# A change to a kernel

A Trainium2 kernel in raw Bass. Each change is traced through the code before it is run; then its result is given, and at the end why.

## The inputs

From the reference program:

~~~python
D_MODEL = 1024
BATCH = 1
SEQ = 2048
DEPTH = 1
ATTN_HEADS = 8
ATTN_KV_HEADS = 2
ATTN_HEAD_DIM = 64
ATTN_GROUP = ATTN_HEADS // ATTN_KV_HEADS
WINDOW = 128
ATTN_BLOCK = 128
ROT_DIM = ATTN_HEAD_DIM // 4
ROPE_THETA = 500000.0
ATTN_Q_WIDTH = ATTN_HEADS * ATTN_HEAD_DIM
ATTN_KV_WIDTH = ATTN_KV_HEADS * ATTN_HEAD_DIM
DN_HEADS = 4
DN_KEY_DIM = 128
DN_VAL_DIM = 128
DN_CONV = 4
DN_CHUNK = 64
DN_K_WIDTH = DN_HEADS * DN_KEY_DIM
DN_V_WIDTH = DN_HEADS * DN_VAL_DIM
DN_CONV_DIM = 2 * DN_K_WIDTH + DN_V_WIDTH
MIX_WIDTH = ATTN_Q_WIDTH + DN_V_WIDTH
FFN_HIDDEN = ((-(-8 * D_MODEL // 3) + 255) // 256) * 256
NORM_EPS = 1e-6
IN_SPLIT_SIZES = (ATTN_Q_WIDTH, ATTN_KV_WIDTH, ATTN_KV_WIDTH, DN_CONV_DIM,
                  DN_HEADS, DN_HEADS, DN_V_WIDTH, D_MODEL, D_MODEL)
IN_WIDTH = sum(IN_SPLIT_SIZES)
kernel_name = "hybrid_swa_sink_gdn_swiglu_adaln"
F32 = jnp.float32
_drawn_inputs = setup_inputs
def setup_inputs(seed: int = 0) -> dict:
    key = jax.random.key(seed)
    ks = jax.random.split(key, 24)
    D = D_MODEL
    def nrm(k, shape, fan_in):
        return jax.random.normal(k, shape, F32) * (fan_in ** -0.5)
    def gain(k, shape):
        return 1.0 + 0.02 * jax.random.normal(k, shape, F32)
    x = jax.random.normal(ks[0], (BATCH, SEQ, D), F32)
    c = jax.random.normal(ks[1], (BATCH, D), F32)
    offset = jax.random.randint(ks[2], (BATCH, 1), 0, 4096, dtype=jnp.int32)
    positions = offset + jnp.arange(SEQ, dtype=jnp.int32)[None, :]
    dt = jnp.exp(jax.random.uniform(ks[13], (DEPTH, DN_HEADS), F32,
                                    jnp.log(0.001), jnp.log(0.1)))
    return {
        "x": x,
        "c": c,
        "positions": positions,
        "ada_w": nrm(ks[3], (DEPTH, D, 6 * D), D),
        "ada_b": 0.01 * jax.random.normal(ks[4], (DEPTH, 6 * D), F32),
        "norm1_g": gain(ks[5], (DEPTH, D)),
        "w_in": nrm(ks[6], (DEPTH, D, IN_WIDTH), D),
        "conv_w": nrm(ks[7], (DEPTH, DN_CONV, 1, DN_CONV_DIM), DN_CONV),
        "q_norm_g": gain(ks[8], (DEPTH, ATTN_HEAD_DIM)),
        "k_norm_g": gain(ks[9], (DEPTH, ATTN_HEAD_DIM)),
        "sinks": 0.5 * jax.random.normal(ks[10], (DEPTH, ATTN_HEADS), F32),
        "a_log": jnp.log(jax.random.uniform(ks[11], (DEPTH, DN_HEADS), F32, 1.0, 16.0)),
        "dt_bias": dt + jnp.log(-jnp.expm1(-dt)),
        "dn_norm_g": gain(ks[12], (DEPTH, DN_VAL_DIM)),
        "w_branch": nrm(ks[14], (DEPTH, MIX_WIDTH, D), ATTN_Q_WIDTH),
        "w_out": nrm(ks[15], (DEPTH, D, D), D),
        "norm2_g": gain(ks[16], (DEPTH, D)),
        "w_gate_up": nrm(ks[17], (DEPTH, D, 2 * FFN_HIDDEN), D),
        "w_down": nrm(ks[18], (DEPTH, FFN_HIDDEN, D), FFN_HIDDEN),
    }
def setup_inputs(seed=0):
    import zlib
    import numpy as np
    out = dict(_drawn_inputs(seed))
    spreads = {}
    factors = {'ada_b': 3.852,
     'norm1_g': 6.297,
     'q_norm_g': 36.043,
     'k_norm_g': 33.046,
     'sinks': 200.0,
     'dn_norm_g': 22.564,
     'norm2_g': 15.323}
    for name, (base, spread) in spreads.items():
        noise = np.random.default_rng([zlib.crc32(name.encode()), seed]).standard_normal(out[name].shape)
        drawn = base * np.exp(spread * noise) if base else spread * noise
        out[name] = __import__('jax').numpy.asarray(drawn.astype(out[name].dtype))
    for name, factor in factors.items():
        out[name] = (out[name] * factor).astype(out[name].dtype)
    return out
~~~

## The kernel

This version passes the check below. Parts that the changes do not touch are left out, as marked.

~~~python
import concourse.bass as bass
from concourse import mybir
import numpy as np
P = 128
D = 1024
SEQ = 2048
HEADS, KV_HEADS, HEAD_DIM = 8, 2, 64
GROUP = HEADS // KV_HEADS
ROT = HEAD_DIM // 4
THETA = 500000.0
DN_HEADS, DN_DIM, TAPS = 4, 128, 4
FFN = 2816
EPS = 1e-6
KD = D // P
BLK = 512
NB = SEQ // BLK
NT = BLK // P
# ... lines 18 to 20 left out
NFT = FFN // P
NPAIR = NFT // 2
HALO = TAPS - 1
PAIRS = tuple(i + GROUP * a for i in range(GROUP) for a in range(KV_HEADS))
BASE = 32
NBASE = P // BASE
NC = NT * DN_HEADS
GROUPS = P // 32
GCK = 32 + NC
# ... lines 30 to 38 left out
U_BRANCH = U_GATE + 2 * KD
U_OUT = U_BRANCH + KD
U_PER = U_OUT + 8
RING = 3
assert U_PER % RING == 0
UW = 1024
# ... lines 45 to 49 left out
J_BRANCH = J_GATE + 2 * KD
J_OUT = J_BRANCH + 2 * KD
J_PER = J_OUT + 8
# ... lines 53 to 86 left out
    for _, kind in UNITS:
# ... lines 88 to 97 left out
ADA_ROWS = (0, 1, 2, 3)
# ... lines 99 to 112 left out
GATE_ORDER = gate_order()
GATE_AT = {step: n for n, step in enumerate(GATE_ORDER)}
N_GATE = len(GATE_ORDER)
# ... lines 116 to 118 left out
N_STEPS = N_GATE + N_DOWN_STEPS
assert N_GATE == 7 * NFT and N_STEPS == 231
SUMMED = [p in (3, 5, 6, 7) for _, p in GATE_ORDER] + [p in (3, 6, 7) for p, _ in DOWN_ORDER]
N_SUMS = sum(SUMMED)
PARTS, W_AHEAD, T_RING = 6, 3, 5
HIDDEN_AT = {1: 0, 2: 1, 3: 2, 5: 3, 6: 4, 7: 5, 4: 6}
FW = 512
def sums_upto(n):
    return sum(SUMMED[:n + 1])
# ... lines 128 to 142 left out
class Signal:
    def __init__(self, sem, per, before=0):
        self.sem, self.per, self.before = sem, per, before
    def at(self, b, n):
        return b * self.per + (self.before + n)
def layer_program(nc, x, cond, pos, ada_w, ada_bc, g1, g2, qkg, sinks, a_log, dt_bias, conv_w,
# ... lines 149 to 154 left out
    def at(name, shape, dt, offset):
        t = nc.alloc_sbuf_tensor_at(name, shape, dt, offset=offset)
        return t, offset + -(-int(np.prod(shape[1:])) * size[dt] // 32) * 32
# ... lines 158 to 204 left out
    w_sa0, _ = at("w_sa0", [P, FW], fp32, top[0] - 2048)
    gc_full, o = at("gc_full", [GCK, DN_HEADS, P], fp32, top[0] - 6144)
    gc_diag, _ = at("gc_diag", [GCK, DN_HEADS, P], fp32r, o)
# ... lines 208 to 224 left out
    t_sq, _ = at("t_sq", [P, 2 * DN_HEADS, P], fp32, place_s)
# ... lines 226 to 235 left out
    tmp_c, _ = at("tmp_c", [NBASE * NC, BASE * BASE // 4], fp32, o)
    inv_c, _ = at("inv_c", [NBASE * NC, BASE, BASE], fp32, zone5 + 18432)
    acc = [at(f"conv_acc{k}", [P, BLK], fp32, place_t + 2048 * k)[0] for k in range(2)]
    ba_sb, _ = at("ba_sb", [P, BLK], fp32, place_d)
    xs, o = at("xs", [P, KD, BLK], fp32, zone5)
    spill, _ = at("spill", [P, 8, BLK], fp32, zone5)
# ... lines 242 to 251 left out
    WQ = NPAIR * FW * 4
    wq = [at(f"wq{q}", [P, NPAIR, FW], fp32, zone1 + q * WQ)[0] for q in range(4)]
# ... lines 254 to 265 left out
    sd, o = at("sd", [P, NPAIR, FW], fp32, zone5)
    sd_tmp = []
    for k in range(3):
        t, o = at(f"sd_tmp{k}", [P, FW], fp32, o)
        sd_tmp.append(t)
    assert o <= top[0]
    td_raw = [at(f"td_raw{k}", [P, BLK], fp32, start + 2048 * k)[0] for k in range(6)]
# ... lines 273 to 278 stand in the diff
    gtm = sb("gtm", [P, P])
    ones = sb("ones", [P, P])
    ident_r = sb("ident_r", [P, P], fp32r)
    w_ba = sb("w_ba", [P, KD, 32])
    gather8 = sb("gather8", [P, 2 * DN_HEADS])
# ... lines 284 to 325 left out
    w_sa1 = sb("w_sa1", [P, FW])
# ... lines 327 to 331 left out
    turn, o = at("turn", [P, NPOS, ROT // 2], fp32, o)
    ang_r, o = at("ang_r", [P, NPOS, ROT // 2], fp32, o)
    park_nt, park_at, park_kd, park_vr, image_t, image_u = [
# ... lines 335 to 340 stand in the diff
    def slot(b, u):
        return (b * U_PER + u) % RING
    def bank(j):
# ... lines 344 to 368 left out
    def sig(name, per, before=0):
        return Signal(nc.alloc_semaphore(name), per, before)
    w_loaded = [nc.alloc_semaphore(f"w_loaded{s}") for s in range(RING)]
# ... lines 372 to 383 left out
    def part_slot(b, n):
        r = n + W_AHEAD
        return 2 * ((U_PER * (b + 1) + r // 2 - 1) % RING) + r % 2
# ... lines 387 to 405 left out
    w_ready = sig("w_ready", U_PER, RING)
    full = sig("full", J_PER, J_PER)
# ... lines 408 to 412 left out
    n_added, n_stat, n_ms, n_pow, n_spread = [
        nc.alloc_semaphore(f"n_{s}") for s in ("added", "stat", "ms", "pow", "spread")]
# ... lines 415 to 423 left out
        sig(s, NT) for s in ("at_squared", "at_ssq", "at_rstd", "qk_ready", "qk_turned", "qT_ready")]
# ... lines 425 to 429 left out
        sig(s, NT) for s in ("tok_turned", "d_sq", "d_ssq", "d_root", "vr_ready", "kd_ready", "masked", "gram", "decays",
                             "f_ready", "q_decayed")]
# ... lines 432 to 439 left out
        sig(s, NT) for s in ("x_prod", "x_ready", "y_prod", "t_merged", "ks_prod", "r_ready", "x2_prod", "x2_ready",
                             "up_prod", "u_merged")]
    z_prod, v_ready, kv_prod, s_ready = (sig("z_prod", NT), sig("v_ready", NT), sig("kv_prod", NT), sig("s_ready", NT, 1))
    o_sq, o_ssq, o_rstd, o_ready, o_turned, dn_saved = [
        sig(s, NT) for s in ("o_sq", "o_ssq", "o_rstd", "o_ready", "o_turned", "dn_saved")]
    oT_high, oT_ready = sig("oT_high", 2), sig("oT_ready", 2)
    gate_open, mg_full, mg_high, mg_ready = [sig(s, KD) for s in ("gate_open", "mg_full", "mg_high", "mg_ready")]
    p_sum, p_high, p_ready, p_used = (sig("p_sum", N_SUMS), sig("p_high", N_STEPS), sig("p_ready", N_STEPS),
                                      sig("p_used", N_STEPS))
    gate_acts, gate_sums = sig("gate_acts", len(ACT_TASKS)), sig("gate_sums", len(SUM_TASKS))
    spill_ready = sig("spill_ready", NPAIR)
    tk_raw, tp_raw, tk_high, tk_ready = sig("tk_raw", 8), sig("tp_raw", 8), sig("tk_high", 20), sig("tk_ready", 20)
# ... lines 452 to 459 stand in the diff
        nc.alloc_semaphore(s) for s in ("consts_in", "cond_in", "pool_set", "pos_in", "picks_set", "picks_summed", "w_ba_in")]
    ada_in = [nc.alloc_semaphore(f"ada_in{k}") for k in range(4)]
    c_silu, ada_rows, ada_kept, ada_done, ada_prod, ada_read, ang_done, sin_done, nea_exp = [
        nc.alloc_semaphore(s) for s in ("c_silu", "ada_rows", "ada_kept", "ada_done", "ada_prod", "ada_read", "ang_done",
                                        "sin_done", "nea_exp")]
# ... lines 465 to 469 left out
    wq_first = [Signal(ada_half[k], 16, 16) for k in range(3)]
    wq_in = {1: Signal(ada_half[3], 48, 16), 2: Signal(x_half, 48, 16), 3: Signal(pos_in, 48, 16)}
    xd_in = [Signal(ada_in[k], 16, (144, 144, 16, 16)[k]) for k in range(4)]
# ... lines 473 to 478 stand in the diff
    x_t = x.rearrange("b k p n -> b p k n")
    out_t = out.rearrange("b k p n -> b p k n")
    with nc.Block() as block:
        @block.sync
        def _(sp):
# ... lines 484 to 492 left out
            for s in (w_ready, full, half_done, silu_done, stored, s_ready):
                sp.sem_inc(s.sem, s.before)
# ... lines 495 to 503 left out
            def load_unit(b, u):
                sp.wait_ge(w_ready.sem, b * U_PER + (u + 1))
                s = slot(b, u)
                sp.dma_start(w_raw[s][:, :], wstream[UNITS[b * U_PER + u][0]]).then_inc(w_loaded[s], 16)
            def load_later(turn):
                former = [t for t in range(turn) if ADA_BUFFER[t] == ADA_BUFFER[turn]]
                if former and former[-1] in ADA_ROWS:
                    sp.wait_ge(ada_rows, ADA_ROWS.index(former[-1]) + 1)
                elif former:
                    sp.wait_ge(ada_done, ADA_SUMS.index(former[-1]) + 1)
                if turn in (8, 9):
                    sp.wait_ge(v_evac, emptied(0, J_OUT, "V"))
# ... lines 516 to 565 left out
            for b in range(NB):
                for u in range(U_PER):
# ... lines 568 to 583 left out
                    if u in (U_BRANCH - 1, U_BRANCH + 1, U_BRANCH + 2):
                        done = (u - U_BRANCH + 2) // 2
                        sp.wait_ge(z_prod.sem, z_prod.at(b, done + 1))
                        load_values(done + 1)
                        if done + 2 < NT:
                            load_key_part(done + 2)
                            load_images(done + 2)
                        sp.wait_ge(kv_prod.sem, kv_prod.at(b, done + 1))
                        load_products(done + 1)
                    if u == U_OUT + 5:
                        sp.wait_ge(full.sem, full.at(b, J_OUT))
# ... lines 595 to 598 left out
                    if u in (U_BRANCH + 3, U_BRANCH + 4):
# ... lines 600 to 604 left out
                        for k in (0, 2):
                            part = slice(4 * (u - U_BRANCH - 3) + k, 4 * (u - U_BRANCH - 3) + k + 2)
                            sp.dma_start(xs[:, part, :], source[:, part, :]).then_inc(x_loaded, 16)
                    if b == 0 and u == U_DN + 9:
                        clear_images()
                    if b == 2 and u < RING:
                        sp.wait_ge(t_ready.sem, t_ready.at(0, (73, 75, 77)[u]))
                    if b or u >= RING:
                        load_unit(b, u)
                if b % 2 == 0:
                    continue
# ... lines 616 to 637 stand in the diff
                        wq_in[q].sem if q else wq_first[k].sem, 16)
                def load_hidden(step):
                    p, kk = DOWN_ORDER[step]
                    place = HIDDEN_AT[p]
                    k = raw_slot(step)
                    sp.dma_start(td_raw[k][:, :], park_t[be][kk, :, place, :]).then_inc(t_loaded[k].sem, 16)
                def load_residual(k):
                    side, first = ((0, 0), (1, 0), (1, 4), (0, 4))[k]
                    part = slice(first, first + 4)
                    sp.dma_start(xd[:, side, part, :], park_x[b - 1 + side][:, part, :]).then_inc(xd_in[k].sem, 16)
                sp.wait_ge(p_used.sem, p_used.at(be, GATE_AT[NFT - 1, 1] + 1))
                load_down(0, 0)
                sp.wait_ge(p_ready.sem, p_ready.at(be, GATE_AT[NFT - 2, 4] + 1))
                for step in range(N_DOWN_STEPS):
                    if step == 0:
                        sp.wait_ge(spilled.sem, spilled.at(be, 16 * (NPAIR - 1)))
                    if step == 2:
                        sp.wait_ge(p_used.sem, p_used.at(be, GATE_AT[NFT - 1, 2] + 1))
                        load_down(0, 1)
                    if step == 3:
                        sp.wait_ge(p_ready.sem, p_ready.at(be, N_GATE))
                    if step == NPAIR - 1:
                        sp.wait_ge(spilled.sem, spilled.at(be, 16 * NPAIR))
# ... lines 661 to 665 left out
                    if step == 5:
                        sp.wait_ge(spill_ready.sem, spill_ready.at(be, NPAIR))
                        sp.dma_start(park_t[be][NPAIR - 1], spill[:, 0:7, :]).then_inc(spilled.sem, 16)
                        sp.wait_ge(p_used.sem, p_used.at(be, N_GATE))
# ... lines 670 to 677 left out
                    if step == 61 and b < LAST:
                        sp.wait_ge(p_ready.sem, p_ready.at(be, N_GATE + 55))
# ... lines 680 to 685 left out
        def _(pool):
# ... lines 687 to 709 left out
            def power(dst, src, width, ready, value, done):
                pool.wait_ge(ready.sem, value)
                pool.tensor_tensor(dst, src, minus_half[:, 0:width], ALU.pow).then_inc(done.sem, 1)
# ... lines 713 to 716 left out
            for b in range(NB):
# ... lines 718 to 726 left out
                    pool.wait_ge(exped.sem, exped.at(b, 2 * t + g + 1))
                    pool.tensor_tensor(a_sum, a_sum, minus_one[:, :], ALU.pow).then_inc(summed.sem, 1)
                def out_power(c):
# ... lines 730 to 735 stand in the diff
                    if p == 6:
                        last = pool.tensor_tensor(out, w_sa[i][:, :], gate[:, 0:FW], ALU.subtract)
                    elif p == 3:
                        pool.wait_ge(p_ready.sem, p_ready.at(be, GATE_AT[i, 5] + 1))
                        last = pool.tensor_tensor(out, gate[:, FW:], w_sb[i][:, :], ALU.subtract)
                    else:
                        pool.wait_ge(p_ready.sem, p_ready.at(be, GATE_AT[i, 6] + 1))
                        last = pool.tensor_tensor(out, gate[:, 0:FW], up[:, 0:FW], ALU.subtract)
# ... lines 744 to 752 stand in the diff
                    first_sum(b, 10)
                    first_sum(b, 11)
                    def third_tile(k):
# ... lines 756 to 783 left out
        def _(act):
# ... lines 785 to 790 left out
            act.activation(cs[:, :], cs[:, :], ACT.Silu).then_inc(c_silu, 1)
            def unit_used(b, u):
                g = b * U_PER + u
                if g >= 0:
                    which, n = LAST_USE[g]
                    signal = full if which == "full" else half_done
                    act.wait_ge(signal.sem, signal.at(0, n))
            def split(b, u):
# ... lines 799 to 801 left out
                act.wait_ge(w_loaded[s], 16 * ((b * U_PER + u) // RING + 1))
                unit_used(b, u - RING)
                if b == 2 and u < RING:
                    act.wait_ge(p_used.sem, p_used.at(0, (229, 231, 227)[u]))
# ... lines 806 to 817 left out
                act.activation(h_hi[:, k, :], source, ACT.Identity, bias=mod_b[:, mod, k:k + 1]).then_inc(n_high.sem, 1)
            def park_tiles(b, c):
                part = slice(2 * c, 2 * c + 2)
                act.wait_ge(x1_out.sem, x1_out.at(b, 2 * c + 2))
# ... lines 822 to 827 stand in the diff
                    act.wait_ge(p_used.sem, p_used.at(be, n - PARTS + 1))
                if n < N_GATE:
                    i, p = GATE_ORDER[n]
                    if (i, p) == (2, 1):
                        act.wait_ge(f_loaded[1].sem, f_loaded[1].at(be, 16))
                    elif p in (1, 4):
                        v = 2 * i + (p == 4)
                        act.wait_ge(f_loaded[v % 4].sem, f_loaded[v % 4].at(be, raw_loads(v)))
                else:
                    p, kk = DOWN_ORDER[n - N_GATE]
                    if p == 1:
                        if kk in (0, 2, 6):
                            act.wait_ge(wq_first[(0, 2, 6).index(kk)].sem, wq_first[(0, 2, 6).index(kk)].at(be, 16))
                    elif kk == 0 and p in (2, 4):
                        act.wait_ge(wq_in[1 if p == 2 else 3].sem, wq_in[1 if p == 2 else 3].at(be, 48))
# ... lines 843 to 848 stand in the diff
                if step < T_RING:
                    act.wait_ge(p_used.sem, p_used.at(be, GATE_AT[NFT - 1, 6 if step < 2 else 3] + 1))
                else:
                    act.wait_ge(p_used.sem, p_used.at(be, N_GATE + step - T_RING + 1))
                act.activation(td_hi[step % T_RING][:, :], td_raw[k][:, :], ACT.Copy).then_inc(t_high.sem, 1)
            def keep_product(be, i, p):
                k, kept, taken = {1: (0, "snap1", "c11"), 5: (1, "snap5", "c22"), 6: (2, "snap2", "c12")}[p]
                act.wait_ge(p_used.sem, p_used.at(be, GATE_AT[i, p] + 1))
# ... lines 857 to 882 left out
            def store_quarter(b, k):
                be = b // 2
                side, first, done = ((0, 0, 8), (1, 0, 24), (1, 4, 20), (0, 4, 28))[k]
                for c in range(2):
                    part = slice(first + 2 * c, first + 2 * c + 2)
                    act.wait_ge(d_evac.sem, d_evac.at(be, done - 2 + 2 * c))
                    act.dma_start(out_t[b - 1 + side, :, part, :], xd[:, side, part, :]).then_inc(out_stored[k].sem, 16)
# ... lines 890 to 892 left out
            act.wait_ge(picks_summed, 1)
            act.activation(rows_of[:, :, :], of_tile[0:GCK, 0, :].unsqueeze(2).to_broadcast([GCK, NT, P]), ACT.Copy
                           ).then_inc(picks_set, 1)
            def keep_rows(turn):
                act.wait_ge(ada_rows, ADA_ROWS.index(turn) + 1)
                if turn == 3:
                    act.wait_ge(ada_prod, 1)
                act.activation(ada_total(turn), ada_bank(turn), ACT.Copy).then_inc(ada_kept, 1)
# ... lines 901 to 922 left out
            def constants():
                act.wait_ge(consts_in, 16 * N_CONSTS)
                act.activation(nea[:, :], al[:, :], ACT.Exp).then_inc(nea_exp, 1)
            def channel_out(b, c):
                act.wait_ge(full.sem, full.at(b, (c + 1 if c < 2 else j_dn(c) + 1)))
                act.activation(qkv[:, c, HALO:], bank(j_dn(c)), ACT.Copy).then_inc(a_evac, 1)
            for b in range(NB):
# ... lines 930 to 933 left out
                act.wait_ge(full.sem, full.at(b, J_BOTH + 2))
# ... lines 935 to 970 left out
                def token_out(c):
                    j = J_AT + 2 * c
                    act.wait_ge(full.sem, full.at(b, j + 2))
                    act.activation(proj[:, :, c * 256:c * 256 + 256], pair(j), ACT.Copy).then_inc(a_evac, 2)
                def z_out(h):
                    act.wait_ge(full.sem, full.at(b, J_Z + h + 1))
# ... lines 977 to 1055 left out
                def gate_out(i):
                    act.wait_ge(full.sem, full.at(b, J_GATE + i + 1))
# ... lines 1058 to 1137 left out
                act.wait_ge(dn_saved.sem, dn_saved.at(b, NT))
# ... lines 1139 to 1151 left out
                split(b, U_OUT + 2)
                for i in range(8):
# ... lines 1154 to 1158 left out
                    if i < 5 or (b % 2 == 0 and i < 7):
                        split(b, U_OUT + i + 3)
                    elif b % 2 and i == 5:
                        high(b, 0)
                    elif b % 2 and i == 6:
                        high(b, 1)
                        high(b, 2)
                    for k in SCALE_AT.get(i, ()):
                        norm_high(N_NEXT[b], k)
# ... lines 1168 to 1173 stand in the diff
                    keep_product(be, i, 1)
                high(b, 6)
                tile_high(be, 5, 0)
# ... lines 1177 to 1204 left out
                for n in range(16, N_STEPS):
                    for k in range(seen, min(n - (PARTS if n < N_GATE else T_RING) + 1, N_GATE)):
# ... lines 1207 to 1231 left out
        def _(dve):
# ... lines 1233 to 1260 left out
            def split(b, u):
# ... lines 1262 to 1265 left out
                dve.tensor_tensor(w_lo[s][:, :], w_raw[s][:, :], w_hi[s][:, :].bitcast(fp32), ALU.subtract
                                  ).then_inc(w_ready.sem, 1)
# ... lines 1268 to 1295 left out
            dve.tensor_tensor(of_tile[:, 0, :], of_tile[:, 0, :], of_tile[:, 1, :], ALU.add).then_inc(picks_summed, 1)
            dve.wait_ge(cond_in, 16 * N_COND)
            dve.wait_ge(c_silu, 1)
# ... lines 1299 to 1353 left out
            def scales():
                dve.wait_ge(consts_in, 16 * N_CONSTS)
                dve.wait_ge(nea_exp, 1)
                dve.tensor_scalar(nea[:, :], nea[:, :], -1.0, None, ALU.mult)
                dve.tensor_scalar(gains[:, 0, :], gains[:, 0, :], HEAD_DIM ** -0.5, None, ALU.mult)
                dve.wait_ge(sin_done, 2)
# ... lines 1360 to 1365 stand in the diff
            def weight_sum(b, n):
                be = b // 2
                if not SUMMED[n]:
# ... lines 1369 to 1374 stand in the diff
                    if p == 5:
                        v = 2 * i + 1
                        dve.wait_ge(f_loaded[v % 4].sem, f_loaded[v % 4].at(be, raw_loads(v)))
                        last = dve.tensor_tensor(out, up[:, 0:FW], up[:, FW:], ALU.add)
                    elif p == 6:
                        if i == 2:
                            dve.wait_ge(f_loaded[0].sem, f_loaded[0].at(be, raw_loads(4)))
                        last = dve.tensor_tensor(out, w_sa[i % 2][:, :], gate[:, 0:FW], ALU.subtract)
                    elif p == 3:
                        last = dve.tensor_tensor(out, gate[:, FW:], w_sb[i % 2][:, :], ALU.subtract)
                    else:
                        last = dve.tensor_tensor(out, gate[:, 0:FW], up[:, 0:FW], ALU.subtract)
                else:
                    p, kk = DOWN_ORDER[n - N_GATE]
                    a11, a12, a21, a22 = [t[:, kk, :] for t in wq]
                    if p == 6:
                        if kk == 0:
                            dve.wait_ge(wq_in[2].sem, wq_in[2].at(be, 48))
                            dve.wait_ge(wq_in[3].sem, wq_in[3].at(be, 48))
                            dve.wait_ge(spilled.sem, spilled.at(be, 16 * NPAIR))
# ... lines 1395 to 1397 left out
                    elif p == 7:
# ... lines 1399 to 1403 left out
                last.then_inc(p_sum.sem, 1)
# ... lines 1405 to 1422 left out
            def hidden_sums(be, q):
# ... lines 1424 to 1430 left out
                dve.tensor_tensor(t4, b21, t2, ALU.subtract).then_inc(spill_ready.sem, 1)
            def add_down(be, p):
# ... lines 1433 to 1437 left out
                for j in range(4):
                    if p == 4 and j < 3:
                        dve.wait_ge(d_last.sem, d_last.at(be, j + 1))
                    elif p == 4:
                        dve.wait_ge(p_used.sem, p_used.at(be, N_STEPS))
# ... lines 1443 to 1445 left out
            def after_step(b, n):
                be = b // 2
                if n >= N_GATE:
                    p, kk = DOWN_ORDER[n - N_GATE]
                    if kk == NPAIR - 1:
                        if p != 4:
                            dve.wait_ge(p_used.sem, p_used.at(be, n + 1))
# ... lines 1453 to 1457 left out
                dve.wait_ge(p_used.sem, p_used.at(be, n + 1))
# ... lines 1459 to 1465 left out
                if i % 2 == 0 and i:
                    dve.wait_ge(spilled.sem, spilled.at(be, 16 * (i // 2)))
                dve.wait_ge(gate_acts.sem, gate_acts.at(be, ACT_TASKS[i, "silu1"]))
                dve.tensor_tensor(spill[:, i % 2, :], bank_of(i, p), c11, ALU.mult).then_inc(gate_sums.sem, 1)
# ... lines 1470 to 1506 left out
            for b in range(NB):
# ... lines 1508 to 1700 left out
                def delta_out(t):
                    dve.wait_ge(o_turned.sem, o_turned.at(b, t + 1))
                    dve.scalar_tensor_tensor(oT[:, 4:8, t * P:t * P + P], m(3), dng[:, 0:1], z_act[:, :, t * P:t * P + P],
                                             ALU.mult, ALU.mult).then_inc(dn_saved.sem, 1)
# ... lines 1705 to 1789 left out
                for i in range(KD + 1):
                    if i < KD:
# ... lines 1792 to 1794 left out
                        dve.wait_ge(full.sem, full.at(b, j + 2))
# ... lines 1796 to 1807 left out
                def add_tile(j, i):
                    dve.wait_ge(full.sem, full.at(b, j + 1))
# ... lines 1810 to 1814 left out
                split(b, U_OUT + 2)
                dve.wait_ge(x1_loaded.sem, x1_loaded.at(b, 16))
                for i in range(KD):
                    add_tile(J_OUT + i, i)
# ... lines 1819 to 1828 left out
                    if i < 5 or (b % 2 == 0 and i < 7):
                        split(b, U_OUT + i + 3)
                    elif b % 2 and i == 5:
                        low(b, 0)
                    elif b % 2 and i == 6:
                        low(b, 1)
                        low(b, 2)
                while waiting:
                    norm_low(N_NEXT[b], waiting.pop(0))
                if b % 2 == 0:
                    continue
# ... lines 1840 to 1845 stand in the diff
                low(b, 5)
                dve.wait_ge(stored.sem, stored.at(b + 1, 0))
                def first_tile(k):
                    norm_scale(which, k, x1[:, k, :])
# ... lines 1850 to 1924 left out
        def _(pe):
            pe.wait_ge(pool_set, 1)
            def ada_product(turn):
                if turn in ADA_ROWS:
                    pe.wait_ge(ada_kept, ADA_ROWS.index(turn) + 1)
                    one = of_32
                else:
                    pe.wait_ge(ada_done, ADA_SUMS.index(turn) + 1)
# ... lines 1933 to 1939 left out
            def ada_row_sums(turn, some=range(KD)):
# ... lines 1941 to 1950 left out
                if KD - 1 in some:
                    last.then_inc(ada_rows, 1)
# ... lines 1953 to 1976 left out
            pe.wait_ge(c_silu, 1)
# ... lines 1978 to 1993 left out
            def by_feature(b, u, j, hi, lo, kk=range(KD), first=0, count=None):
                s, n = slot(b, u), 3 * len(kk)
                count = n if count is None else count
                if first == 0:
                    pe.wait_ge(w_ready.sem, w_ready.at(b, u + 1))
                    free_bank(b, j)
                for i in range(first, first + count):
                    k, part = kk[i // 3], i % 3
# ... lines 2002 to 2014 left out
            def by_token(b, u, j, half, hi, lo, kn=4, between=None):
                s = slot(b, u)
                pe.wait_ge(w_ready.sem, w_ready.at(b, u + 1))
# ... lines 2018 to 2020 left out
                for t in range(NT):
                    if t == 2 and between is not None:
                        between()
                    for k in range(kn):
                        for part in range(3):
                            l = (lo if part == 1 else hi)[:, half * kn + k, t * P:t * P + P]
                            w = (w_lo if part == 2 else w_hi)[s][:, k * 256:k * 256 + 256]
                            first = half == 0 and k == 0 and part == 0 and t % 2 == 0
                            final = half == 1 and k == kn - 1 and part == 2
# ... lines 2030 to 2036 left out
            def product(out, k, tile, hi, lo, c, first, last):
                for part in range(3):
                    w = (fw_lo if part == 2 else fw_hi)[k][:, c * P:c * P + P]
                    done = pe.matmul(out, w, (lo if part == 1 else hi)[:, tile, :] if tile is not None else (lo if part == 1 else hi),
                                     start=(first and part == 0), stop=(last and part == 2), skip_group_check=True)
                return done
            def gate_bank_free(b, i, p):
                be = b // 2
                if p == 1 and i < 2:
                    pe.wait_ge(s_ready.sem, s_ready.at(b, NT))
                    pe.wait_ge(dn_saved.sem, dn_saved.at(b, NT))
                elif p == 1:
                    if i >= 3:
                        pe.wait_ge(gate_sums.sem, gate_sums.at(be, SUM_TASKS[i - 3, "hid"]))
                elif p in (2, 5) and i >= 2:
                    pe.wait_ge(gate_sums.sem, gate_sums.at(be, SUM_TASKS[i - 2, {2: "c11", 5: "c12"}[p]]))
                elif p in (2, 5):
                    pe.wait_ge(v_evac, emptied(b, J_OUT + (5 if p == 2 else 7) + i, "V"))
                elif p in (6, 3, 7):
                    pe.wait_ge(gate_acts.sem, gate_acts.at(be, ACT_TASKS[i, {6: "snap1", 3: "snap5", 7: "snap2"}[p]]))
                else:
                    pe.wait_ge(gate_sums.sem, gate_sums.at(be, SUM_TASKS[i, "c22"]))
# ... lines 2059 to 2065 stand in the diff
                done = product(bank_of(i, p), part_slot(b, n), first + k, hi, lo, k, k == 0 and p in (1, 2, 5), k == 3)
                if k == 3:
                    done.then_inc(p_used.sem, 1)
            def down_product(b, n, j):
                step = n - N_GATE
                p, kk = DOWN_ORDER[n - N_GATE]
                k = step % T_RING
                out = flat_bank((4 if p in (2, 5, 3) else 0) + j)
                return product(out, part_slot(b, n), None, td_hi[k][:, :], td_lo[k][:, :], j, kk == 0 and p in (1, 2, 5),
                               kk == NPAIR - 1)
            for b in range(NB):
                def feature_pair(u, j, hi, lo, kk, ready, steps=1):
                    for k in kk:
                        ready(k)
                        for s in range(2):
                            last = by_feature(b, u + s, j + s * steps, hi, lo, kk, first=3 * k, count=3)
                            if k == kk[-1]:
                                last.then_inc(full.sem, 1 if s else steps)
                def feature_unit(u, j, hi, lo, steps=1):
                    by_feature(b, u, j, hi, lo).then_inc(full.sem, steps)
                if b == 0:
                    for k in range(KD):
# ... lines 2088 to 2096 left out
                        for c in range(2):
                            last = by_feature(b, U_DN + c, c, h_hi, h_lo, first=3 * k, count=3)
                            if k == KD - 1:
                                last.then_inc(full.sem, 1)
                else:
# ... lines 2102 to 2105 left out
                    by_feature(b, U_DN, 0, h_hi, h_lo, first=12, count=12).then_inc(full.sem, 1)
                    by_feature(b, U_DN + 1, 1, h_hi, h_lo).then_inc(full.sem, 1)
                by_group(b, J_BOTH, h_hi, h_lo).then_inc(full.sem, 2)
                for c in range(2, DNT):
                    feature_unit(U_DN + c, j_dn(c), h_hi, h_lo)
                    if c == 2:
                        pe.wait_ge(a_evac, emptied(b, J_BOTH + 2, "A"))
                        pe.sem_inc(alone, 1)
# ... lines 2114 to 2122 left out
                def token_half(u, j, half, between=None):
                    last = by_token(b, u + half, j, half, h_hi, h_lo, between=between)
                    if half:
                        last.then_inc(full.sem, 2)
# ... lines 2127 to 2130 left out
                def turn_features(t):
                    if t == 0:
                        pe.wait_ge(silu_done.sem, silu_done.at(b, 8))
                        pe.wait_ge(g_all.sem, g_all.at(b, 1))
                        pe.wait_ge(picks_set, 1)
# ... lines 2136 to 2179 left out
                def fill(count):
                    count = min(count, 16 * 24 - left[0])
                    while count:
# ... lines 2183 to 2185 left out
                        if at_ + n == 24:
                            last.then_inc(full.sem, 1)
# ... lines 2188 to 2224 left out
                def each(out, lhs, rhs, done):
                    for h in range(DN_HEADS):
                        last = pe.matmul(out[:, h, :], lhs(h), rhs(h), start=True, stop=True)
                    last.then_inc(done.sem, 1)
# ... lines 2229 to 2272 left out
                def delta_products(t):
                    pe.wait_ge(v_ready.sem, v_ready.at(b, t + 1))
                    pe.wait_ge(ak_loaded.sem, ak_loaded.at(b, 32 * (t + 1)))
                    if t:
                        pe.wait_ge(dn_saved.sem, dn_saved.at(b, t))
# ... lines 2278 to 2350 left out
                def branch(i, side):
                    u, j = U_BRANCH + i, J_BRANCH + 2 * i + side
                    if side == 0:
                        pe.wait_ge(w_ready.sem, w_ready.at(b, u + 1))
# ... lines 2355 to 2365 left out
                    if side:
                        last.then_inc(full.sem, 2)
# ... lines 2368 to 2400 left out
                for n in range(16, N_GATE):
                    if n == N_GATE - 1:
                        pe.wait_ge(p_ready.sem, p_ready.at(be, N_GATE + 1))
                        pe.wait_ge(t_ready.sem, t_ready.at(be, 1))
                        pe.wait_ge(gate_sums.sem, gate_sums.at(be, SUM_TASKS[NFT - 1, "c12"]))
# ... lines 2406 to 2409 left out
                for n in range(N_GATE, N_STEPS):
                    step = n - N_GATE
                    p, kk = DOWN_ORDER[step]
                    pe.wait_ge(p_ready.sem, p_ready.at(be, n + 1))
                    pe.wait_ge(t_ready.sem, t_ready.at(be, step + 1))
                    if kk == 0 and p == 1:
                        pe.wait_ge(gate_sums.sem, gate_sums.at(be, SUM_TASKS[NFT - 1, "c12"]))
                    elif kk == 0 and p == 2:
                        pe.wait_ge(gate_sums.sem, gate_sums.at(be, SUM_TASKS[NFT - 1, "hid"]))
                    elif kk == 0:
                        pe.wait_ge(d_evac.sem, d_evac.at(be, 4 * (DOWN_PRODUCTS.index(p) - 1)))
                    if n < N_STEPS - 2:
                        for j in (range(4) if step else (3,)):
                            done = down_product(b, n, j)
                        done.then_inc(p_used.sem, 1)
# ... lines 2425 to 2429 left out
                for j in range(4):
                    first_half = down_product(b, N_STEPS - 2, j)
                    if j == 3:
                        first_half.then_inc(p_used.sem, 1)
                    done = down_product(b, N_STEPS - 1, j)
                    done.then_inc(p_used.sem if j == 3 else d_last.sem, 1)
# ... lines 2436 to 2489 left out
~~~

## The check

Each version is built for the chip and then run in the instruction-level simulator with its race detector on. The run must end, and the outputs must be finite and agree with the reference within bounds. A version can fail by a data race, a semaphore race, a deadlock, NaN or inf, wrong values, a read of memory that it has not written, or a refusal by the build. The simulator fills memory that was never written with NaN and refuses most reads of bytes that still belong to an earlier tile. The race detector takes semaphore waits and drains, with what follows from them, as order. Queue order serves between TensorE's matmuls and transposes, except in the row-tile case below; on another engine it does not order a compute instruction's write after an earlier compute instruction's read, whatever the distance. It also counts as data races, when nothing orders them, two engines on one PSUM bank and 32-partition quadrant, reads included; two matmuls from different row tiles of one tiling mode into one bank and quadrant; and two Pool instructions in which different Q7 cores both read or both write the same 16 partitions, the cores being counted from each operand's start partition. A wait on an engine's compute instruction covers its earlier compute instructions. Most reads of SBUF or PSUM bytes last written under another tensor's name are refused, padding included.

## Change 1, to the kernel above

~~~diff
--- before.py
+++ after.py
@@ -273,6 +273,7 @@
     place_hi = start + RING * UW * 4
     place_lo = place_hi + RING * UW * 4
     fw_hi = [at(f"fw_hi{k}", [P, FW], fp32r, place_hi + 2048 * k)[0] for k in range(PARTS)]
+    fw_both, _ = at("fw_both", [P, 2, RING * UW], fp32, place_hi)
     fw_lo = [at(f"fw_lo{k}", [P, FW], fp32r, place_lo + 2048 * k)[0] for k in range(PARTS)]
     ident = sb("ident", [P, P])
     tri = sb("tri", [P, P])
@@ -335,6 +336,7 @@
         nc.dram_tensor(f"scratch_{n}", (P, NC, P), fp32, kind="Internal").ap()
         for n in ("nt", "at", "kd", "vr", "t", "u")]
     park_x = [nc.dram_tensor(f"scratch_x{b}", (P, KD, BLK), fp32, kind="Internal").ap() for b in range(NB)]
+    park_w = nc.dram_tensor("scratch_parts", (N_GATE, P, 2, FW), fp32, kind="Internal").ap()
     park_t = [nc.dram_tensor(f"scratch_hid{k}", (NPAIR, P, 7, BLK), fp32, kind="Internal").ap() for k in range(NB // 2)]
     gb = nc.alloc_psum_tensor("gb", [P, 4 * 512], fp32)
     mb = nc.alloc_psum_tensor("mb", [P, 4 * 512], fp32)
@@ -452,8 +454,11 @@
     raw_in = [nc.alloc_semaphore(f"raw_in{k}") for k in range(6)]
     slots = [sum(raw_slot(step) == k for step in range(N_DOWN_STEPS)) for k in range(6)]
     gate_loads = [16 * (2 * NFT // 4 + (k == 1)) if k < 4 else 0 for k in range(6)]
-    f_loaded = [Signal(raw_in[k], gate_loads[k] + 16 * slots[k]) for k in range(4)]
-    t_loaded = [Signal(raw_in[k], gate_loads[k] + 16 * slots[k], gate_loads[k]) for k in range(6)]
+    uses = [[n for n in range(N_GATE) if part_slot(1, n) == k] for k in range(PARTS)]
+    per_raw = [16 * (slots[k] + len(uses[k])) for k in range(6)]
+    f_loaded = [Signal(raw_in[k], per_raw[k]) for k in range(4)]
+    t_loaded = [Signal(raw_in[k], per_raw[k], gate_loads[k]) for k in range(6)]
+    parts_in = [Signal(raw_in[k], 0, gate_loads[k] + 16 * slots[k]) for k in range(6)]
     t_high, t_ready = sig("t_high", N_DOWN_STEPS), sig("t_ready", N_DOWN_STEPS)
     d_evac, d_last = sig("d_evac", 28), sig("d_last", 3)
     consts_in, cond_in, pool_set, pos_in, picks_set, picks_summed, w_ba_in = [
@@ -473,6 +478,10 @@
     out_stored = [Signal(w_ba_in, 32, 16), Signal(cond_in, 32, 16 * N_COND), Signal(consts_in, 32, 16 * N_CONSTS),
                   sig("out_last", 32)]
     spilled = Signal(zeroed, 16 * NPAIR, 16 * 2 * NT)
+    parts_out = [Signal(sem, 0, before) for sem, before in (
+        (c_silu, 1), (ada_kept, len(ADA_ROWS)), (nea_exp, 1), (picks_set, 1), (picks_summed, 1), (ada_rows, len(ADA_ROWS)))]
+    def parts_count(n):
+        return 16 * (uses[part_slot(1, n)].index(n) + 1)
     def wait_alone(eng, signal, value):
         eng.wait_ge(signal.sem, value)
         eng.sem_inc(alone, 1)
@@ -616,22 +625,44 @@
                 be = b // 2
                 def load_raw(v, tile=None):
                     sp.dma_start(gate_raw(b, v)[:, :], wgate[v if tile is None else tile]).then_inc(f_loaded[v % 4].sem, 16)
-                for i in range(NFT):
-                    for v in (2 * i, 2 * i + 1):
-                        if v < 3:
-                            sp.wait_ge(w_ready.sem, w_ready.at(b, U_OUT + 6 + v))
-                        elif v == 3:
-                            sp.wait_ge(dn_saved.sem, dn_saved.at(b, NT))
-                        else:
-                            sp.wait_ge(p_ready.sem, p_ready.at(be, GATE_AT[i - 2, 4 if v % 2 else 7] + 1))
-                        load_raw(v, 4 if v == 1 else v)
-                    if i == 1:
-                        sp.wait_ge(p_ready.sem, p_ready.at(be, GATE_AT[2, 2] + 1))
-                        load_raw(1)
-                    if i % 2 and i >= 3:
-                        q = i // 2 - 1
-                        sp.wait_ge(spill_ready.sem, spill_ready.at(be, q + 1))
-                        sp.dma_start(park_t[be][q], spill[:, 0:7, :]).then_inc(spilled.sem, 16)
+                def store_hidden(q):
+                    sp.wait_ge(spill_ready.sem, spill_ready.at(be, q + 1))
+                    sp.dma_start(park_t[be][q], spill[:, 0:7, :]).then_inc(spilled.sem, 16)
+                def load_parts(n):
+                    k = part_slot(b, n)
+                    if n < PARTS:
+                        sp.wait_ge(full.sem, full.at(b, J_OUT + (6, 7, 7, 8, 8, 6)[n]))
+                    else:
+                        sp.wait_ge(p_used.sem, p_used.at(be, n - PARTS + 1))
+                    if n == 0:
+                        for done in range(PARTS):
+                            sp.wait_ge(parts_out[done].sem, parts_out[done].at(0, 16 * len(uses[done])))
+                    sp.dma_start(fw_both[:, :, k * FW:k * FW + FW], park_w[n]).then_inc(parts_in[k].sem, 16)
+                if be == 0:
+                    for i in range(NFT):
+                        for v in (2 * i, 2 * i + 1):
+                            if v < 3:
+                                sp.wait_ge(w_ready.sem, w_ready.at(b, U_OUT + 6 + v))
+                            elif v == 3:
+                                sp.wait_ge(dn_saved.sem, dn_saved.at(b, NT))
+                            else:
+                                sp.wait_ge(p_ready.sem, p_ready.at(be, GATE_AT[i - 2, 4 if v % 2 else 7] + 1))
+                            load_raw(v, 4 if v == 1 else v)
+                        if i == 1:
+                            sp.wait_ge(p_ready.sem, p_ready.at(be, GATE_AT[2, 2] + 1))
+                            load_raw(1)
+                        if i % 2 and i >= 3:
+                            q = i // 2 - 1
+                            sp.wait_ge(spill_ready.sem, spill_ready.at(be, q + 1))
+                            sp.dma_start(park_t[be][q], spill[:, 0:7, :]).then_inc(spilled.sem, 16)
+                if be:
+                    for n in range(N_GATE):
+                        load_parts(n)
+                        for q in range(NPAIR - 1):
+                            if n == GATE_AT[2 * q + 1, 4] + 8:
+                                store_hidden(q)
+                    for k in range(PARTS):
+                        sp.wait_ge(parts_in[k].sem, parts_in[k].at(0, 16 * len(uses[k])))
                 pieces = (slice(0, 2), slice(2, 6), slice(6, NPAIR))
                 def load_down(q, k):
                     sp.dma_start(wq[q][:, pieces[k], :], wdown[q][:, pieces[k], :]).then_inc(
@@ -730,6 +761,8 @@
                     power(o_rs[:, :], o_ss[:, :], DN_HEADS, o_ssq, o_ssq.at(b, c + 1), o_rstd)
                 def first_sum(b, n):
                     be = b // 2
+                    if be:
+                        return
                     i, p = GATE_ORDER[n]
                     gate, up = gate_raw(b, 2 * i), gate_raw(b, 2 * i + 1)
                     out = weight_part(b, n)
@@ -744,9 +777,10 @@
                     last.then_inc(p_sum.sem, 1)
                 def first_sums(b):
                     be = b // 2
-                    for v in (0, 2):
-                        pool.wait_ge(f_loaded[v].sem, f_loaded[v].at(be, 16))
-                    pool.wait_ge(p_sum.sem, p_sum.at(be, 2))
+                    if be == 0:
+                        for v in (0, 2):
+                            pool.wait_ge(f_loaded[v].sem, f_loaded[v].at(be, 16))
+                        pool.wait_ge(p_sum.sem, p_sum.at(be, 2))
                     first_sum(b, 8)
                     first_sum(b, 9)
                     pool.drain()
@@ -822,6 +856,11 @@
                 act.dma_start(park_x[b][:, part, :], x1[:, part, :]).then_inc(stored.sem, 16)
             def high(b, n):
                 be, r = b // 2, n + W_AHEAD
+                if be and n < N_GATE:
+                    return
+                if not be and PARTS <= n < N_GATE + PARTS:
+                    done = parts_out[part_slot(b, n - PARTS)]
+                    act.wait_ge(done.sem, done.at(0, parts_count(n - PARTS)))
                 if n < PARTS:
                     act.wait_ge(full.sem, full.at(b, J_OUT + (6, 7, 7, 8, 8, 6)[n]))
                 else:
@@ -843,6 +882,10 @@
                 if SUMMED[n]:
                     act.wait_ge(p_sum.sem, p_sum.at(be, sums_upto(n)))
                 act.activation(fw_hi[part_slot(b, n)][:, :], weight_part(b, n), ACT.Copy).then_inc(p_high.sem, 1)
+                if not be and 2 <= n < N_GATE + 2:
+                    k = part_slot(b, n - 2)
+                    act.wait_ge(p_ready.sem, p_ready.at(be, n - 1))
+                    act.dma_start(park_w[n - 2], fw_both[:, :, k * FW:k * FW + FW]).then_inc(parts_out[k].sem, 16)
             def token_high(b, step):
                 be, k = b // 2, raw_slot(step)
                 act.wait_ge(t_loaded[k].sem, t_loaded[k].at(be, 16 * (step // 6 + 1)))
@@ -1168,6 +1211,8 @@
                 if b % 2 == 0:
                     continue
                 be = b // 2
+                if be:
+                    act.sem_inc(p_high.sem, N_GATE)
                 for n in (3, 4, 5):
                     high(b, n)
                 for i in range(2):
@@ -1360,6 +1405,8 @@
                 dve.drain()
             def low(b, n):
                 be, k = b // 2, part_slot(b, n)
+                if be and n < N_GATE:
+                    return
                 dve.wait_ge(p_high.sem, p_high.at(be, n + 1))
                 dve.tensor_tensor(fw_lo[k][:, :], weight_part(b, n), fw_hi[k][:, :].bitcast(fp32), ALU.subtract
                                   ).then_inc(p_ready.sem, 1)
@@ -1369,6 +1416,8 @@
                     return
                 out = weight_part(b, n)
                 dve.drain()
+                if be and n < N_GATE:
+                    return
                 if n < N_GATE:
                     i, p = GATE_ORDER[n]
                     gate, up = gate_raw(b, 2 * i), gate_raw(b, 2 * i + 1)
@@ -1840,6 +1889,9 @@
                 be, which = b // 2, N_OUT[b]
                 if b == 1:
                     dve.tensor_tensor(d_bias[:, :], mod_b[:, 1, 4:8], mod_b[:, 1, 0:4], ALU.subtract)
+                if be:
+                    dve.sem_inc(p_ready.sem, N_GATE)
+                    dve.sem_inc(p_sum.sem, sums_upto(N_GATE - 1))
                 low(b, 3)
                 low(b, 4)
                 norm_mean(which)
@@ -2059,7 +2111,11 @@
             def gate_product(b, n, k):
                 i, p = GATE_ORDER[n]
                 if k == 0:
-                    pe.wait_ge(p_ready.sem, p_ready.at(b // 2, n + 1))
+                    if b // 2:
+                        landed = parts_in[part_slot(b, n)]
+                        pe.wait_ge(landed.sem, landed.at(0, parts_count(n)))
+                    else:
+                        pe.wait_ge(p_ready.sem, p_ready.at(0, n + 1))
                     gate_bank_free(b, i, p)
                 hi, lo, first = {1: (h_hi, h_lo, 0), 2: (h_hi, h_lo, 4), 3: (b22_hi, b22_lo, 0), 4: (t4_hi, t4_lo, 0),
                                  5: (t1_hi, t1_lo, 0), 6: (t2_hi, t2_lo, 0), 7: (t3_hi, t3_lo, 0)}[p]
~~~

### Trace

1. The diff, hunk by hunk.
 - `fw_both`: new fp32 name, [128, 2, 3072], at `place_hi`.
 - `park_w`: new DRAM scratch of 154 entries [128, 2, 512].
 - `uses`, `per_raw`, `parts_in`: recount `raw_in[0..5]`.
 - `parts_out`, `parts_count`: reuse `c_silu`, `ada_kept`, `nea_exp`, `picks_set`, `picks_summed`, `ada_rows`.
 - sync: for be=0 the raw gate loads stay; for be=1 there are 154 `load_parts` and the hidden stores.
 - Pool: `first_sum` returns when be=1, and the waits in `first_sums` are guarded.
 - ACT: `high` returns for be=1 gate steps. For be=0 it gains a wait on `parts_out`, and a store of step n-2.
 - ACT `sem_inc(p_high, N_GATE)`; DVE `sem_inc` on `p_ready` and `p_sum`; `low` and `weight_sum` return early.
 - PE: `gate_product` waits on `parts_in` when b=3.

2. Geometry of `fw_both`. One plane is RING*UW*4 = 3*1024*4 = 12288 bytes, and `place_lo = place_hi + 12288`. Part k of hi lies at place_hi + 2048k, which is `fw_both[:, 0, 512k:512k+512]`. Plane 1 starts at place_hi + 12288 = `place_lo`, so part k of lo is `fw_both[:, 1, 512k:...]`. Six parts of 2048 bytes fill a plane exactly. The addresses agree, and no new SBUF is taken.

3. Slots. `part_slot` has r = n+3, and U_PER % 3 == 0 removes b. n=0: r=3, slot 1. n=1: slot 2. n=2: slot 3. n=3: slot 4. n=4: slot 5. n=5: r=8, slot 0. n=6: r=9, slot 1 again. The period is 6. With 154 steps, slots 1 to 4 have 26 uses, slots 5 and 0 have 25. `parts_count(n)` is 16*(n//6+1), so n=0 gives 16 and n=153 (slot 4, index 25) gives 416.

4. Are the `raw_in` counts right? During be=0 the semaphore gets `gate_loads[k]`, then 16*`slots[k]`. `parts_in.at(0, v)` is that sum plus v. After the parts it stands at gate_loads + 16*(slots + uses), and `t_loaded.at(1, 0)` = per_raw + gate_loads, the same number. Closed. For k=4 and 5 gate_loads is 0, and the same identity holds.

5. Could two DMAs in flight fill one `parts_in` count? `load_parts(6)` waits `p_used.at(1, 1)`, which follows PE's product 0, which waited for the full 16 of load 0. Slot loads are thus one at a time. The closing wait on every `parts_in` precedes the later loads of `td_raw`. Closed.

6. The reused semaphores. `c_silu` reaches 1, `ada_rows` and `ada_kept` reach 4, and the others 1, all before b=1. `parts_out` begins at those values. Its DMAs are issued in b=1 by ACT, long after the printed early waits such as `dve.wait_ge(c_silu, 1)`. `high(n)` for n from 6 waits the store of n-6 before writing the slot, so one store per slot is in flight. Closed on printed lines.

7. Does the store of step n-2 deadlock? In `high(2)` ACT waits `p_ready.at(0, 1)`, given by `low(0)`, which DVE runs at i=5 after `high(0)`. `high(5)` needs `low(3)`, which DVE runs after the norm_low calls; their `norm_high` calls precede it on ACT. `high(6)` needs `low(4)`, the next DVE line. `high(7)` needs `low(5)`, and `high(5)` has been issued by then. In the middle, `high(80)` waits for `low(78)`, two steps back. The last store, n-2 = 153, is issued in `high(155)`, inside the down steps. Lines between are left out, but no printed cycle appears.

8. Are store and overwrite ordered? `fw_hi[k]` is rewritten by `high(n)` after `parts_out` covers n-6. `fw_lo[k]` is rewritten by `low(n)`, which waits `p_high` n+1, after that. For steps 154 to 159 the condition `n < N_GATE + PARTS` keeps the wait. Closed. The store's reads are ordered after their writes: `p_ready` n-1 covers `low(n-2)`, and `low(n-2)` waited for `high(n-2)`.

9. Under which name are the store's bytes written? ACT writes `act.activation(fw_hi[part_slot(b, n)][:, :], ...)`, tensor `fw_hi{k}`. DVE writes `dve.tensor_tensor(fw_lo[k][:, :], ...)`, tensor `fw_lo{k}`. The store reads `fw_both[:, :, k * FW:k * FW + FW]`, tensor `fw_both`, a separate `at(...)` allocation with its own name. In b=1 nothing has written under `fw_both`: its only writer is `load_parts`, which runs only `if be:`. First trip: `high(b=1, 2)` stores n=0, slot 1, whose 2048 hi bytes per partition were last written as `fw_hi1` and whose lo bytes as `fw_lo1`. The check refuses most reads of bytes last written under another tensor's name. Ordering by `p_ready` does not change the name. It is not a view of the same handle either: a `.bitcast(fp32)` of `fw_hi[k]`, as in `low`, would keep the name, but `fw_both` does not.

10. The way back has the same shape. In b=3 the DMA writes `fw_both`, and PE `product` reads `(fw_lo if part == 2 else fw_hi)[k]`, last written under `fw_both`. That is a second refusal, met later. The bytes themselves would be the right ones.

11. Remaining places. The early credits of N_GATE to `p_high` and `p_ready` keep `p_ready.at(1, N_GATE+1)` reachable by the first down part. `sums_upto(153)` matches the skipped gate sums. `load_parts(0)` waits all `parts_out`, so every DRAM entry is written before its read. For n < 6 it waits `full` as `high` did. DMA operands are SBUF and DRAM only, both fp32, so no cast is asked of the ACT or sync queue; the Trainium skill's page on DMA ties casts to GpSimd. Waits on `f_loaded` at be=1 are gone from `high`, `weight_sum` and `first_sums`.

12. Weighing. Addresses, slot counts and semaphore totals agree. The certain fault is the store in `high(1, 2)`: it reads, as `fw_both`, bytes last written as `fw_hi1` and `fw_lo1`. It occurs on every schedule and before the reload of step 10. The forecast is a refused read of another tensor's bytes.

Verdict before the run: it reads memory that it has not written, or goes out of bounds (chance of passing: 8 in 100).

### Result

The version read memory that it had not written, or went out of bounds.

~~~text
RuntimeError: Attempt to read data for sbuf tensor fw_both_188 (id: 145) accessed memory that's potentially conflicting with
  - fw_hi1_183 (line 156, 
~~~

## Trying a fix

Steps 9 and 10 already found this. The refused `fw_both_188` is the source of the ACT store to `park_w`; `fw_hi1_183` is slot 1, used by part 0, the first one stored. The message is cut after "line 156", before any `fw_lo1` entry. The b=3 reload has the same slip towards PE and needs the same cure.

~~~diff
--- before.py
+++ after.py
@@ -274,5 +274,4 @@
     place_lo = place_hi + RING * UW * 4
     fw_hi = [at(f"fw_hi{k}", [P, FW], fp32r, place_hi + 2048 * k)[0] for k in range(PARTS)]
-    fw_both, _ = at("fw_both", [P, 2, RING * UW], fp32, place_hi)
     fw_lo = [at(f"fw_lo{k}", [P, FW], fp32r, place_lo + 2048 * k)[0] for k in range(PARTS)]
     ident = sb("ident", [P, P])
@@ -456,5 +455,5 @@
     gate_loads = [16 * (2 * NFT // 4 + (k == 1)) if k < 4 else 0 for k in range(6)]
     uses = [[n for n in range(N_GATE) if part_slot(1, n) == k] for k in range(PARTS)]
-    per_raw = [16 * (slots[k] + len(uses[k])) for k in range(6)]
+    per_raw = [16 * (slots[k] + 2 * len(uses[k])) for k in range(6)]
     f_loaded = [Signal(raw_in[k], per_raw[k]) for k in range(4)]
     t_loaded = [Signal(raw_in[k], per_raw[k], gate_loads[k]) for k in range(6)]
@@ -482,5 +481,5 @@
         (c_silu, 1), (ada_kept, len(ADA_ROWS)), (nea_exp, 1), (picks_set, 1), (picks_summed, 1), (ada_rows, len(ADA_ROWS)))]
     def parts_count(n):
-        return 16 * (uses[part_slot(1, n)].index(n) + 1)
+        return 32 * (uses[part_slot(1, n)].index(n) + 1)
     def wait_alone(eng, signal, value):
         eng.wait_ge(signal.sem, value)
@@ -637,6 +636,7 @@
                     if n == 0:
                         for done in range(PARTS):
-                            sp.wait_ge(parts_out[done].sem, parts_out[done].at(0, 16 * len(uses[done])))
-                    sp.dma_start(fw_both[:, :, k * FW:k * FW + FW], park_w[n]).then_inc(parts_in[k].sem, 16)
+                            sp.wait_ge(parts_out[done].sem, parts_out[done].at(0, 32 * len(uses[done])))
+                    for side, part in enumerate((fw_hi[k], fw_lo[k])):
+                        sp.dma_start(part[:, :].bitcast(fp32), park_w[n, :, side, :]).then_inc(parts_in[k].sem, 16)
                 if be == 0:
                     for i in range(NFT):
@@ -663,5 +663,5 @@
                                 store_hidden(q)
                     for k in range(PARTS):
-                        sp.wait_ge(parts_in[k].sem, parts_in[k].at(0, 16 * len(uses[k])))
+                        sp.wait_ge(parts_in[k].sem, parts_in[k].at(0, 32 * len(uses[k])))
                 pieces = (slice(0, 2), slice(2, 6), slice(6, NPAIR))
                 def load_down(q, k):
@@ -886,5 +886,6 @@
                     k = part_slot(b, n - 2)
                     act.wait_ge(p_ready.sem, p_ready.at(be, n - 1))
-                    act.dma_start(park_w[n - 2], fw_both[:, :, k * FW:k * FW + FW]).then_inc(parts_out[k].sem, 16)
+                    for side, part in enumerate((fw_hi[k], fw_lo[k])):
+                        act.dma_start(park_w[n - 2, :, side, :], part[:, :].bitcast(fp32)).then_inc(parts_out[k].sem, 16)
             def token_high(b, step):
                 be, k = b // 2, raw_slot(step)
~~~

Every store and reload now names `fw_hi` or `fw_lo`, so both refusals close. Two transfers add 32 per part; `per_raw`, `parts_count` and both closing waits follow, so every wait still asks for all increments outstanding on its slot. The bitcast keeps both DMA sides fp32. The main risk is a build refusal of fp32r matmul operands written as fp32; a fault in left-out gate lines could also appear. A pass is somewhat more likely than not. Chance of passing: 62 in 100.

The patched version passed the check.

The pass confirms that stores and reloads under the writers' names are accepted, with 32 counted per part, and the feared build refusal of fp32r operands did not come; the patched version was not run on a chip. The patch only quiets the check: the same bytes move between the same places. It gives up the single transfer for both halves, so the 154 stores and 154 loads become 308 each. No run tested the reload hunk alone.

## Why change 1 failed

The deciding rule is the check's own, stated with it: most reads of SBUF or PSUM bytes last written under another tensor's name are refused, and the store's read was one of them. Before the change, `high` and `low` wrote each part under the names that PE's `product` reads, and no DMA touched the parts.

By the printed waits, a chip would move the right bytes in the failing version too (not run), so only the checker objects.

The trace in hindsight. Step 9 decided it, and its prediction of the first refused read holds.

Recounted: slots 1, 2, 3, 4, 5, 0 with 26 uses for slots 1 to 4 and 25 for the others; `parts_count(153)` is 416 in the failing version and 832 in the patched version; `high(80)` waits for `low(78)`.

Step 10's second refusal, on the way back in b=3, was not reached in the failing version; the patched version does not have it, since load and matmul now use the same names. The pass also supports steps 4 to 8 on waits and deadlock, for the simulator only, with the counts of 16 per part doubled. Step 7 rested partly on left-out lines, as it says of itself.

To carry over. When a change gives bytes a second tensor name, for example a wider tensor laid over existing ones so that one DMA can move them together, check under which tensor name each byte was last written before every read, in both directions; correct addresses and waits do not satisfy this check.
